# A change to a kernel

A Trainium2 kernel in Tile. Each change is traced through the code before it is run; then its result is given, and at the end why.

## The inputs

From the reference program:

~~~python
D_MODEL = 1024
BATCH = 1
SEQ = 128
DEPTH = 2
DEC_BATCH = 1
DEC_SEQ = 512
PAST_LEN = 128
GRID_W = 64
ROPE_BASE = 10000.0
EPS = 1e-6
Q_BLOCK = 128
CHUNK = 128
D_FF = 4 * D_MODEL
N_MOD = 6
H_A = 4
NOPE_A = 64
ROPE_A = 32
V_A = 64
Q_RANK = 256
KV_RANK = 128
H_B = 4
DH_B = 32
H_C = 8
P_C = 64
N_C = 64
G_C = 2
CONV_K = 5
D_INNER = H_C * P_C
CONV_DIM = D_INNER + 2 * G_C * N_C
SPLIT_SIZES = (Q_RANK, KV_RANK, ROPE_A, H_B * 2 * DH_B, H_B * 2 * DH_B, H_B * 2 * DH_B, D_INNER, CONV_DIM, 2 * H_C)
D_IN_PROJ = sum(SPLIT_SIZES)
MIX_WIDTH = H_A * V_A + H_B * 2 * DH_B + D_INNER
kernel_name = 'hybrid_mla_diff_ssd_flow_step'
~~~

The reference program's inputs, by name, type and shape:

~~~text
x_prompt: float32 [1, 128, 1024]
x_sample: float32 [1, 512, 1024]
cache_mla_ckv: float32 [1, 2, 128, 128]
cache_mla_krope: float32 [1, 2, 128, 32]
cache_diff_k: float32 [1, 2, 128, 4, 64]
cache_diff_v: float32 [1, 2, 128, 4, 64]
state_ssm: float32 [1, 2, 2, 8, 64, 64]
c: float32 [1, 1024]
c_ctx: float32 [1024]
norm1_g: float32 [2, 1024]
norm2_g: float32 [2, 1024]
w_ada: float32 [2, 1024, 6144]
b_ada: float32 [2, 6144]
w_in: float32 [2, 1024, 2480]
w_out: float32 [2, 1024, 1024]
mla_q_norm_g: float32 [2, 256]
mla_kv_norm_g: float32 [2, 128]
w_uq: float32 [2, 256, 384]
w_ukv: float32 [2, 128, 512]
mla_qk_norm_q: float32 [2, 96]
mla_qk_norm_k: float32 [2, 96]
diff_q_norm_g: float32 [2, 32]
diff_k_norm_g: float32 [2, 32]
diff_lq1: float32 [2, 32]
diff_lk1: float32 [2, 32]
diff_lq2: float32 [2, 32]
diff_lk2: float32 [2, 32]
diff_subln_g: float32 [2, 64]
ssm_conv_w: float32 [2, 5, 768]
ssm_conv_b: float32 [2, 768]
ssm_A_log: float32 [2, 2, 8]
ssm_dt_bias: float32 [2, 2, 8]
ssm_D: float32 [2, 8]
ssm_norm_g: float32 [2, 512]
w_ff1: float32 [2, 1024, 4096]
w_ff2: float32 [2, 4096, 1024]
~~~

## The kernel

This version passes the check below. Parts that the changes do not touch are left out, as marked.

~~~python
import contextlib
import math
from contextlib import ExitStack
import numpy as np
import concourse.bass as bass
import concourse.bacc as bacc
import concourse.tile as tile
from concourse import mybir
from concourse.bass_utils import run_bass_kernel_spmd
F32 = mybir.dt.float32
F32R = mybir.dt.float32r
AF = mybir.ActivationFunctionType
ALU = mybir.AluOpType
AX = mybir.AxisListType
PSUM = bass.MemoryType.PSUM
MARK = None
P = 128
D = 1024
KD = D // P
NCTX = 128
NLAT = 512
T = NCTX + NLAT
NT = T // P
HT = T // 2
DEPTH = 2
EPS = 1e-6
D_FF = 4096
GRID_W = 64
H_A, NOPE, ROPE, V_A = 4, 64, 32, 64
QK_A = NOPE + ROPE
H_B, DH = 4, 32
H_C, P_C, N_C, G_C, CONV_K = 8, 64, 64, 2, 5
D_INNER = H_C * P_C
C_CQ, C_CKV, C_KR, C_DQ, C_DK, C_DV, C_Z, C_XBC, C_DT = 0, 256, 384, 416, 672, 928, 1184, 1696, 2464
VEC = {}
ROW = {}
def _table(tab, items):
    off = 0
    for name, n in items:
        tab[name] = (off, n)
        off += n
    return off
NVEC = _table(VEC, [("g1", 8), ("g2", 8), ("bada", 48), ("gq", 2), ("gkv", 1), ("convw", 30), ("convb", 6), ("gsub", 1), ("gssm", 4)])
NROW = _table(ROW, [("qkq", 96), ("qkk", 96), ("dqg", 32), ("dkg", 32), ("lq1", 32), ("lk1", 32), ("lq2", 32),
                    ("lk2", 32), ("alog", 16), ("dtb", 16), ("dd", 8)])
UNIT = {}
def _units():
    items = []
    for nm_ in ("dq", "dk"):
        for hf in range(2):
            items.append((f"{nm_}{hf}", 4 * 256))
    for hf in range(2):
        items.append((f"dv{hf}", 4 * 272))
    for j in range(6):
        items.append((f"xbc{j}", 1024))
    for hf in range(2):
        items.append((f"z0{hf}", 4 * 256))
    for hf in range(2):
        items.append((f"z1{hf}", 4 * 288))
    for j in range(3):
        items.append((f"c{j}", 1024))
    items.append(("wuq", 2 * 384))
    items.append(("wukv", 512))
    for m in range(8):
        items.append((f"wo1_{m}", 6 * 128))
    for h in range(2):
        items.append((f"wo2_{h}", 4 * 2 * 128))
    for q in range(4):
        for m in range(8):
            items.append((f"f1_{q}_{m}", 1024))
        for m in range(8):
            items.append((f"f2_{q}_{m}", 1024))
    return items
NW = _table(UNIT, _units())
SLOT = 1152
GW = T + 2
ADA_T = [(0, 5)] + [(1, j) for j in (1, 0, 2, 3, 4, 5)]
NG, NX, NXS = 44, 7, 8
NWR, NWH, NWL = 2, 3, 2
def build(nc, tc, a, ctx):
    vec, act, pool, pe = nc.vector, nc.scalar, nc.gpsimd, nc.tensor
    cp = ctx.enter_context(tc.tile_pool(name="cp", bufs=1))
    sp = ctx.enter_context(tc.tile_pool(name="sp", bufs=1))
    wp = ctx.enter_context(tc.tile_pool(name="wp", bufs=3))
    psp = ctx.enter_context(tc.tile_pool(name="psp", bufs=1, space=PSUM))
    dp = ctx.enter_context(tc.tile_pool(name="dp", bufs=1, space=bass.MemoryType.DRAM))
    def mark(s):
        if MARK:
            MARK(nc, s)
    @contextlib.contextmanager
    def after(ins):
        with ExitStack() as st_:
            for i_ in ins:
                st_.enter_context(tc.issue_after(i_.ins))
            yield
    def ahead(n):
        return tc.high_priority(offset=n) if n else contextlib.nullcontext()
    uid = [0]
    def nm(s):
        uid[0] += 1
        return f"{s}_{uid[0]}"
    def size(shape):
        n = 1
        for s in shape[1:]:
            n *= s
        return n
    def G(shape, dt=F32, name="g"):
        assert size(shape) <= GW, shape
        return sp.tile(list(shape), dt, tag="G", name=nm(name), bufs=NG)
    def X(shape, dt=F32, name="t"):
        assert size(shape) <= 648, shape
        return sp.tile(list(shape), dt, tag="X", name=nm(name), bufs=NX)
    def Y(shape, dt=F32, name="t"):
        assert size(shape) <= 512, shape
        return sp.tile(list(shape), dt, tag="Y", name=nm(name), bufs=NXS)
    def S(shape, tag, bufs=2, dt=F32):
        return sp.tile(list(shape), dt, tag=tag, name=nm(tag), bufs=bufs)
    def PA(name="pa"):
        return psp.tile([P, 2, 512], F32, tag="pa", name=nm(name), bufs=2)
    def PB(name="pb"):
        return psp.tile([P, 512], F32, tag="pb", name=nm(name), bufs=3)
    def PF(name="pf"):
        return psp.tile([P, 512], F32, tag="pf", name=nm(name), bufs=1)
    def f(ap):
        return ap.bitcast(F32)
    class Part:
        def __init__(self, gen, n, front=0):
            self.gen, self.n, self.k, self.live, self.front = gen, n, 0, True, front
        def step(self):
            try:
                with ahead(self.front):
                    next(self.gen)
                self.k += 1
            except StopIteration:
                self.live = False
    def weave(need, *more):
        parts = list(need) + list(more)
        while any(p.live for p in need):
            e = min((p for p in parts if p.live), key=lambda p: (p.k + 0.5) / p.n)
            e.step()
    class Lag:
        def __init__(self, n):
            self.n, self.q = n, []
        def add(self, fn):
            self.q.append(fn)
            while len(self.q) > self.n:
                self.q.pop(0)()
        def flush(self):
            while self.q:
                self.q.pop(0)()
                yield
    def skewed(gens):
        live, gens = [], list(gens)
        while gens or live:
            if gens:
                live.append(gens.pop(0))
            for g in list(live):
                if next(g, live) is live:
                    live.remove(g)
                yield
    masksr = cp.tile([P, 5, P], F32R, name="masksr")
    identr = cp.tile([P, P], F32R, name="identr")
    ident, ones = f(identr), f(masksr[:, 4])
    never = cp.tile([P, 2, P], F32R, name="never")
    blk2 = cp.tile([P, 2], F32, name="blk2")
    kinds = cp.tile([P, 13], F32, name="kinds")
    vecs = cp.tile([P, DEPTH, NVEC], F32, name="vecs")
    sc = cp.tile([P, KD, 2], F32, name="sc")
    sct = cp.tile([P, KD, 2], F32, name="sct")
# ... lines 170 to 172 left out
    xsave = dp.tile([P, KD, T], F32, name="xsave")
    def load_x(src, k, q=nc.sync):
        x[k] = G([P, T], name="x")
        q.dma_start(x[k], src[:, k])
    pool.memset(ones, 1.0)
    mhalf = cp.tile([P, 32], F32, name="mhalf")
    pool.memset(mhalf, -0.5)
    M_LF, M_LB, M_SF, M_SB = range(4)
    def V(l, name, i=0, n=1):
        o = VEC[name][0] + i
        return vecs[:, l, o:o + n]
# ... lines 184 to 186 left out
    def rsqrt(v, n):
        r = S([P, n], f"r{n}", 4)
        pool.tensor_tensor(out=r, in0=v, in1=mhalf[:, :n], op=ALU.pow)
        return r
    def raw_weights(l, name):
        off, n = UNIT[name]
        raw = wp.tile([P, SLOT], F32, tag="wr", name=nm("wr"), bufs=NWR)
        nc.sync.dma_start(raw[:, :n], a["W"][l, :, off:off + n])
        return raw
    def split(raws, n, eng=vec):
        hi = wp.tile([P, SLOT], F32R, tag="wh", name=nm("wh"), bufs=NWH)
        lo = wp.tile([P, SLOT], F32R, tag="wl", name=nm("wl"), bufs=NWL)
        w = n // len(raws)
        for i, r in enumerate(raws):
            cs = slice(i * w, (i + 1) * w)
            act.copy(out=hi[:, cs], in_=r[:, :w])
            eng.tensor_tensor(out=lo[:, cs], in0=r[:, :w], in1=f(hi[:, cs]), op=ALU.subtract)
        return hi, lo
    class Weights:
        def __init__(self, l, names, ahead, raws={}):
            self.l, self.names, self.ahead, self.raws, self.made = l, names, ahead, raws, {}
            self.pos = 0
        def __call__(self, name):
            end = min(self.names.index(name) + 1 + self.ahead, len(self.names))
            while self.pos < end:
                n = self.names[self.pos]
                raws = self.raws.get(n) or [raw_weights(self.l, n)]
                self.made[n] = split(raws, UNIT[n][1], pool if n in ON_POOL else vec)
                self.pos += 1
            return self.made[name]
    def evac_split(hi, lo, src):
        act.copy(out=hi, in_=src)
        vec.tensor_tensor(out=lo, in0=src, in1=f(hi), op=ALU.subtract)
    def halves(ps):
        return [(ps[:, h, :HT], slice(h * HT, (h + 1) * HT)) for h in range(2)]
    def fm(outs, hi, lo, xh, xl, ks, first, last):
        for i, k in enumerate(ks):
            wh, wl = hi[:, i * P:(i + 1) * P], lo[:, i * P:(i + 1) * P]
            for w, xx, s, e in ((wh, xh, k == first, False), (wh, xl, False, False), (wl, xh, False, k == last)):
                for o, ts in outs:
                    pe.matmul(o, w, xx[k][:, ts], start=s, stop=e)
    def fm_unit(hi, lo, xh, xl, cut=None):
        ps = PA("fm")
        fm((cut or halves)(ps), hi, lo, xh, xl, range(KD), 0, KD - 1)
        return ps
    PIECES = ((0, 0, 128, 0, 0), (0, 128, 320, 128, 1), (1, 0, 320, 320, 1))
    v2 = lambda t_: t_.rearrange("p (h t) -> p h t", h=2)
    mods = [cp.tile([P, 6, KD, 2], F32, name=f"mod{l}") for l in range(DEPTH)]
    amul = [cp.tile([P, 2, KD, 2], F32, name=f"amul{l}") for l in range(DEPTH)]
    shh = [cp.tile([P, 2, KD, 2], F32R, name=f"shh{l}") for l in range(DEPTH)]
    shl = [cp.tile([P, 2, KD, 2], F32R, name=f"shl{l}") for l in range(DEPTH)]
    def ada_finish(l, j, ps, ms=slice(0, KD)):
        n = ms.stop - ms.start
        b = V(l, "bada", j * 8 + ms.start, n)
        vec.tensor_tensor(out=mods[l][:, j, ms], in0=ps, in1=b.unsqueeze(2).to_broadcast([P, n, 2]), op=ALU.add)
        if j in (1, 4):
            g = V(l, "g1" if j == 1 else "g2", ms.start, n)
            vec.scalar_tensor_tensor(out=amul[l][:, j // 4, ms], in0=mods[l][:, j, ms], scalar=1.0,
                                     in1=g.unsqueeze(2).to_broadcast([P, n, 2]), op0=ALU.add, op1=ALU.mult)
        if j in (0, 3):
            evac_split(shh[l][:, j // 3, ms], shl[l][:, j // 3, ms], mods[l][:, j, ms])
    sch = cp.tile([P, KD, 4], F32R, name="sch")
    scz = cp.tile([P, KD, 4], F32R, name="scz")
# ... lines 250 to 253 left out
    class AdaPE:
        def __init__(self, l, j, on_pool):
            self.l, self.j, self.n, self.raws, self.on_pool = l, j, 0, [], on_pool
        def fetch(self):
            h = len(self.raws) // KD
            for k in range(KD):
                self.raws.append(G([P, 512], name="war"))
                c = self.j * 1024 + h * 512
                nc.sync.dma_start(self.raws[-1], a["w_ada"][k * P:(k + 1) * P, c:c + 512])
        def step(self, n=1):
            for _ in range(n):
                if self.n == 2 * KD:
                    return
                h, k = divmod(self.n, KD)
                if k == 0:
                    self.ps = PB("adap")
                raw = self.raws[self.n]
                hi, lo = Y([P, 512], F32R, name="wah"), Y([P, 512], F32R, name="wal")
                act.copy(out=hi, in_=raw)
                (pool if self.n in self.on_pool else vec).tensor_tensor(out=lo, in0=raw, in1=f(hi), op=ALU.subtract)
                pe.matmul(self.ps[:4], sch[:, k, :], hi, start=(k == 0), stop=False)
                pe.matmul(self.ps[:4], scz[:, k, :], lo, start=False, stop=(k == KD - 1))
                self.n += 1
                if k == KD - 1:
                    self.half(h)
        def half(self, h):
            pt = PB("adat")
            row = X([4, 512], name="adarow")
            act.copy(out=row, in_=self.ps[:4])
            for m in range(4):
                pe.transpose(pt[:, 4 * m:4 * m + 4], row[:, m * P:(m + 1) * P], ident[:4, :4])
            p4 = pt[:, :16].rearrange("p (m q v) -> p m q v", q=2, v=2)
            sm = S([P, 4, 2], "adah", 2)
            act.copy(out=sm, in_=p4[:, :, 1])
            vec.tensor_tensor(out=sm, in0=p4[:, :, 0], in1=sm, op=ALU.add)
            ada_finish(self.l, self.j, sm, slice(4 * h, 4 * h + 4))
    def ada_dve(l, j):
        def fetch(i):
            qr, k2 = divmod(i, 4)
            raw = Y([P, 2, 256], name="wa")
            nc.sync.dma_start(raw, a["w_ada"][k2 * 256:(k2 + 1) * 256, j * 1024 + qr * 256:j * 1024 + (qr + 1) * 256]
                              .rearrange("(k p) c -> p k c", p=P))
            return raw
        pt = S([P, 8, 2], "adapt", 2)
        raws = [fetch(0), fetch(1)]
        def columns(qr, acc):
            pp = PB("adad")
            for m in range(2):
                for v in range(2):
                    c = 2 * m + v
                    pe.matmul(pp[:, c:c + 1], acc[:, v, m * P:(m + 1) * P], ones[:, 0:1], start=True, stop=True)
            act.copy(out=pt[:, qr * 2:qr * 2 + 2], in_=pp[:, :4].rearrange("p (m v) -> p m v", v=2))
# ... lines 306 to 333 left out
        yield
    def ada_all(items):
        for l, j in items:
            for _ in ada_dve(l, j):
                mark("fill")
                yield
                mark("fill")
    def ada_rows(items):
        mark("fill")
        row = [[Y([P, 512], name="crow") for _ in range(2)] for _ in range(2)]
# ... lines 344 to 351 left out
        def fetch(i):
            l, j, m, h = units[i]
            raw = Y([P, 512], name="wa")
            nc.sync.dma_start(raw, a["w_adaT"][ADA_T.index((l, j)), m, :, h * 512:(h + 1) * 512])
            return raw
# ... lines 357 to 378 left out
    class Norm:
        def __init__(self, early=True):
            self.zh, self.zl, self.early = [], [], early
        def square(self, k, eng=pool):
            sq = X([P, T], name="nsq")
            if self.early:
                act.activation(out=sq, in_=x[k], func=AF.Square)
            else:
                pool.tensor_tensor(out=sq, in0=x[k], in1=x[k], op=ALU.mult)
            if k == 0:
                self.acc = sq
            else:
                eng.tensor_tensor(out=self.acc, in0=self.acc, in1=sq, op=ALU.add)
# ... lines 392 to 404 left out
        def rows(self):
            pss = PB("nss")
            for t in range(NT):
                ts = slice(t * P, (t + 1) * P)
                pe.matmul(pss[:, t:t + 1], self.acc[:, ts], ones[:, 0:1], start=True, stop=True)
            v = S([P, NT], "v5", 2)
            vec.tensor_scalar(out=v, in0=pss[:, :NT], scalar1=1.0 / D, scalar2=EPS, op0=ALU.mult, op1=ALU.add)
            self.r = rsqrt(v, NT)
        def spread(self):
            R = S([P, T], "nR", 1)
            for t0, t1 in ((0, 4), (4, 5)):
                pr = PB("nrb")
                for t in range(t0, t1):
                    o = (t - t0) * P
                    pe.matmul(pr[:, o:o + P], self.r[:, t:t + 1].to_broadcast([P, P]), ident, start=True, stop=True)
                act.copy(out=R[:, t0 * P:t1 * P], in_=pr[:, :(t1 - t0) * P])
            self.R = R
        def out(self, ps):
            fl = ps.rearrange("p h t -> p (h t)")
            t_ = (X if self.early else G)([P, T], name="un")
            vec.tensor_tensor(out=v2(t_), in0=fl[:, 2:1022].rearrange("p (h t) -> p h t", h=2)[:, :, :HT],
                              in1=v2(self.R), op=ALU.mult)
            if not self.early:
                return t_, None
            b = S([P, 2], "bsh", 3)
            act.copy(out=b, in_=ps[:, 0, 0:2])
            return t_, b
    def residual(l, j, m, ps, hs=(0, 1)):
        for h, c0, c1, t0, v in PIECES:
            if h in hs:
                n = c1 - c0
                src = ps[:, h, c0:c1] if len(hs) == 2 else ps[:, c0:c1]
                vec.scalar_tensor_tensor(out=x[m][:, t0:t0 + n], in0=src, scalar=mods[l][:, j, m, v:v + 1],
                                         in1=x[m][:, t0:t0 + n], op0=ALU.mult, op1=ALU.add)
    def zhalves(ps, c=0):
        return [(ps[:, 0, c:HT + 2], slice(c, HT + 2)), (ps[:, 1, :HT], slice(HT + 2, T + 2))]
    def first_units(W, names, nrm, then=None, late=None):
        ps = [PA("fm") for _ in names]
# ... lines 443 to 457 left out
    def load_rows(l):
        rows = S([P, NROW], "rows", 1)
        nc.sync.dma_start(rows, a["rows"][l])
        return rows
    def mixing(l, nrm, fill, late=None, raws={}):
        scA, scB = QK_A ** -0.5, DH ** -0.5
        W = Weights(l, ["xbc0", "xbc1", "xbc2", "xbc3", "dv0", "dv1", "xbc4", "xbc5"] + ORDER, 0 if late else 1, raws)
        rows = load_rows(l) if l else rows0
        def R(name, i=0, n=None):
            o, m = ROW[name]
            return rows[:, o + i:o + i + (m if n is None else n)]
# ... lines 469 to 474 left out
        def padded(ps, z=None):
# ... lines 476 to 500 left out
            def finish():
                mark(f"{l}xbc")
                th = X([P, 648], name="cth")
                act.activation(out=th[:, :644], in_=cv[:, :644], func=AF.Tanh)
                so = G([P, T], name="xs")
                for o, c, n in ((0, 0, NCTX), (NCTX, NCTX + 4, NLAT)):
                    vec.scalar_tensor_tensor(out=so[:, o:o + n], in0=th[:, c:c + n], scalar=1.0, in1=cv[:, c:c + n],
                                             op0=ALU.add, op1=ALU.mult)
                xs[j] = so
# ... lines 510 to 529 left out
        W.ahead = 1
# ... lines 531 to 538 left out
        ps = [PA("fm") for _ in range(2)]
# ... lines 540 to 579 left out
        def tables(gname, off, tag):
            tcg = S([P, NT, 32], tag + "c", 1)
            tsg = S([P, NT, 32], tag + "s", 1)
            g = R(gname, off, 32)
            pool.tensor_tensor(out=tcg, in0=ropec, in1=g.unsqueeze(1).to_broadcast([P, NT, 32]), op=ALU.mult)
            for hv in range(2):
                for pr_ in range(2):
                    d0, s0 = 16 * hv + 8 * pr_, 16 * hv + 8 * (1 - pr_)
                    pool.tensor_tensor(out=tsg[:, :, d0:d0 + 8], in0=ropes[:, :, d0:d0 + 8],
                                       in1=g[:, s0:s0 + 8].unsqueeze(1).to_broadcast([P, NT, 8]), op=ALU.mult)
            return tcg, tsg
# ... lines 591 to 607 left out
        TP = ((0, 1), (2, 3), (4,))
# ... lines 609 to 682 left out
        for _ in parts:
# ... lines 684 to 736 left out
                        def later(h=h, i=i, key=key, n=n, box=box):
                            mark(lab)
                            pt = PB("stkT")
                            for m in range(2):
                                for t in range(n):
                                    c = (2 * m + t) * P
                                    pe.matmul(pt[:96, c:c + P], box[:, t, m], identr, start=True, stop=True)
                            st_ = G([96, 2, 2, P], F32R, name="stk")
                            act.copy(out=st_[:, :, :n], in_=pt[:96].rearrange("p (m t c) -> p m t c", m=2, t=2)[:, :, :n])
                            stacks[h, key, i] = st_
# ... lines 747 to 783 left out
        def projections():
            for what in PORDER:
                if what == "z":
                    yield from gate(0, ["z00", "z01"], 256)
                    yield from gate(1, ["z10", "z11"], 288)
                elif what == "dq":
                    yield from dqk(["dq0", "dq1"], tq, qB, False)
                elif what == "dk":
                    yield from dqk(["dk0", "dk1"], tk, kB, True)
                else:
                    yield from lowrank()
        mCh, mCl = [], []
        def ssd():
            lab = f"{l}ssd"
            mark(lab)
            NB = NT * 16
# ... lines 800 to 827 left out
            def transposed(c):
                ptx = PB("xT")
                for j in range(4):
                    pe.transpose(ptx[:, j * P:(j + 1) * P], xs[j][:, chunk(c)], ident)
                xtm[c] = G([P, 512], name="xtm")
                act.copy(out=xtm[c], in_=ptx)
                ptb = PB("bT")
                pe.transpose(ptb[:, :P], bT[:, chunk(c)], ident)
                bps[c] = Y([P, P], name="bp")
                act.copy(out=bps[c], in_=ptb[:, :P])
# ... lines 838 to 903 left out
            def weighted(c):
                xw = []
                for g in range(2):
                    xw.append(Y([P, 2, 4, 64], name="xw"))
                    for d in range(2):
                        pool.tensor_tensor(out=xw[g][:, d], in0=xtm[c][:, g * 256:(g + 1) * 256].rearrange("p (h q) -> p h q", h=4),
                                           in1=wst[:, c, d * 8 + g * 4:d * 8 + g * 4 + 4].unsqueeze(2).to_broadcast([P, 4, 64]),
                                           op=ALU.mult)
                return xw
            def states(c, xw):
                mark(lab)
                pst = PB("st")
                for g in range(2):
                    gs = slice(g * 64, g * 64 + 64)
                    pe.matmul(pst[gs], bps[c][:, gs], xw[g].rearrange("p d h q -> p (d h q)"), start=True, stop=True)
                st[c] = G([P, 512], name="st")
                act.copy(out=st[c], in_=pst)
# ... lines 921 to 952 left out
            def begin(c):
                mark(lab)
                cbm[c] = Y([P, 2, P], name="cbm")
                for g in range(2):
                    gs = slice(g * 64, g * 64 + 64)
                    pcb = PB("cb")
                    pe.matmul(pcb[:, :P], bT[gs, chunk(c)], cT[gs, chunk(c)], start=True, stop=True)
                    act.copy(out=cbm[c][:, g], in_=pcb[:, :P])
# ... lines 961 to 976 left out
            def diag(c, g):
                mark(lab)
                if g == 0:
                    py[c] = PF("yd")
                for h in range(4):
                    os_ = slice((g * 4 + h) * 64, (g * 4 + h) * 64 + 64)
                    pe.matmul(py[c][:, os_], eg[c, g][:, h], xtm[c][:, os_], start=True, stop=True)
# ... lines 984 to 1005 left out
            def gated(c):
                mark(lab)
                y = ys[c]
                sq = X([P, 512], name="ysq")
                ss = S([P, 1], "yss", 2)
                act.activation(out=sq, in_=y, func=AF.Square, accum_out=ss)
                vv = S([P, 1], "yvv", 2)
                vec.tensor_scalar(out=vv, in0=ss, scalar1=1.0 / D_INNER, scalar2=EPS, op0=ALU.mult, op1=ALU.add)
                r = rsqrt(vv, 1)
                act.activation(out=y, in_=y, func=AF.Copy, scale=r)
# ... lines 1016 to 1042 left out
            mCl.extend(G([P, T], F32R, name="mCl") for _ in range(4))
            def out(pt, j, src, ts):
                g_ = V(l, "gssm", j)
                act.activation(out=mCh[j][:, ts], in_=src, func=AF.Copy, scale=g_)
                vec.scalar_tensor_tensor(out=mCl[j][:, ts], in0=src, scalar=g_, in1=f(mCh[j][:, ts]),
                                         op0=ALU.mult, op1=ALU.subtract)
# ... lines 1049 to 1064 left out
        def qk_finish(xn, t, gname, tabs, out):
            g = R(gname, 0, NOPE)
            vec.tensor_tensor(out=out[:, :, :NOPE], in0=xn[:, :, :NOPE],
                              in1=g.unsqueeze(1).to_broadcast([P, 4, NOPE]), op=ALU.mult)
            tmp = X([P, 4, 32], name="ropetmp")
            rope_add(out[:, :, NOPE:], xn[:, :, NOPE:], tabs, t, 4, tmp)
# ... lines 1071 to 1171 left out
        KT = [2, 3, 4, 5, 1]
        def softmax(ps_view, ov, two, su):
            nb = S([P, 1], "nb", 4)
            with ahead(A_MAX):
                vec.tensor_reduce(out=nb, in_=ps_view, axis=AX.XY if two else AX.X, op=ALU.max, negate=True)
            with ahead(A_EXP):
                act.activation(out=ov, in_=ps_view, func=AF.Exp, bias=nb, accum_out=su)
        def pv(probs, vt, h, evac, lab):
            pc_ = [None] * 5
            for i in range(6):
                mark(lab)
                if i < 5:
                    pt_ = PB("pT")
                    with ahead(A_PT):
                        for q in range(4):
                            pe.transpose(pt_[:, q * P:(q + 1) * P], probs[q][:, i * P:(i + 1) * P], ident)
                        pc_[i] = Y([P, 512], name="pT")
                        act.copy(out=pc_[i], in_=pt_)
                if i:
                    if i == 1:
                        po = PB("po")
                    kt = KT[i - 1]
                    for q in range(4):
                        pe.matmul(po[:, q * 64:(q + 1) * 64], pc_[i - 1][:, q * P:(q + 1) * P],
                                  vt[kt // 2][:, kt % 2, h],
                                  start=(i == 1 and q == 0), stop=(i == 5 and q == 3))
                if i == 5:
                    evac(po[:, :256].rearrange("p (t d) -> p t d", d=64))
                yield
        def pv_ctx(probs, vt, evac, lab):
            mark(lab)
            pt_ = PB("pTc")
            for h in range(4):
                pe.transpose(pt_[:, h * P:(h + 1) * P], probs[h], ident)
            pc_ = Y([P, 512], name="pT")
            act.copy(out=pc_, in_=pt_)
            yield
            mark(lab)
            po = PB("poc")
            for h in range(4):
                pe.matmul(po[:, h * 64:(h + 1) * 64], pc_[:, h * P:(h + 1) * P], vt[0][:, 0, h],
                          start=True, stop=True)
            evac(po[:, :256].rearrange("p (h d) -> p h d", d=64))
            yield
        def turned(o, j, scale=None):
            mixh[j], mixl[j] = G([P, T], F32R, name="mixh"), G([P, T], F32R, name="mixl")
            for t0, t1 in ((0, 4), (4, 5)):
                pt_ = PB("oT")
                for t in range(t0, t1):
                    pe.transpose(pt_[:, (t - t0) * P:(t - t0 + 1) * P], o[:, t], ident)
                ts = slice(t0 * P, t1 * P)
                src = pt_[:, :(t1 - t0) * P]
                if scale is None:
                    evac_split(mixh[j][:, ts], mixl[j][:, ts], src)
                else:
                    act.activation(out=mixh[j][:, ts], in_=src, func=AF.Copy, scale=scale)
                    vec.scalar_tensor_tensor(out=mixl[j][:, ts], in0=src, scalar=scale, in1=f(mixh[j][:, ts]),
                                             op0=ALU.mult, op1=ALU.subtract)
        def attention(scores_ctx, scores, make_pv_ctx, make_pv, lab, close=None):
            live = []
            def pvstep(n):
                while n and live:
                    try:
                        next(live[0])
                        n -= 1
                    except StopIteration:
                        live.pop(0)
            fins = []
            def finish(n):
                for _ in range(n):
                    fins.pop(0)()
            cprobs = []
            prev = None
            for h in range(4):
                probs = []
                for qi in range(4):
                    mark(lab)
                    n = len(fins)
                    pr, fin_ = scores(h, qi + 1)
                    fins.append(fin_)
                    probs.append(pr)
                    finish(n)
                    if qi == 0 and prev is not None:
                        live.append(make_pv(h - 1, prev))
                        pvstep(1 if len(live) > 1 else 0)
                    else:
                        pvstep(PVS[qi])
                    if qi == 1:
                        mark(lab)
                        if h == 0:
                            cpr = Y([P, 4, P], name="cprob")
                        fins.append(scores_ctx(h, cpr[:, h]))
                        cprobs.append(cpr[:, h])
                    yield
                prev = probs
            finish(len(fins))
            live.append(make_pv_ctx(cprobs))
            pvstep(2)
            if close:
                live.append(close(0))
            live.append(make_pv(3, prev))
            if close:
                live.append(close(1))
            while live:
                pvstep(1)
                yield
        mixh, mixl = {}, {}
        su0 = S([P, NT, H_B], "su0", 1)
        def diff_combine(pr0, pr1, t, h, su1):
            s0 = su0[:, t, h:h + 1]
            r = S([P, 1], "rs2", 4)
            with ahead(A_CMB):
                vec.reciprocal(out=r, in_=su1)
                vec.scalar_tensor_tensor(out=r, in0=r, scalar=nlam, in1=s0, op0=ALU.mult, op1=ALU.mult)
                vec.tensor_scalar(out=pr1, in0=pr1, scalar1=r, scalar2=None, op0=ALU.mult)
                pool.tensor_tensor(out=pr0, in0=pr0, in1=pr1, op=ALU.add)
        oB = []
        def att_b():
            lab = f"{l}attB"
            oB.extend(G([P, NT, P], name="oB") for _ in range(2))
            def pair(o):
                return o.rearrange("p t (h d) -> p t h d", d=64)
            def need(h):
                while (h, 0, 2) not in stacks:
                    p_stack.step()
            def maps(h, t, ps2, pr):
                su1 = S([P, 1], "su2", 4)
                for m in range(2):
                    softmax(ps2[m], pr[m], False, su1 if m else su0[:, t, h:h + 1])
                return lambda: diff_combine(pr[0], pr[1], t, h, su1)
            def scores_ctx(h, out):
                ps = PA("scBc")
                for m in range(2):
                    pe.matmul(ps[:, m, :P], stacks[h, 0, 0][:, m, 0], stacks[h, 1, 0][:, m, 0], start=True, stop=True)
                return maps(h, 0, [ps[:, m, :P] for m in range(2)], [out, X([P, P], name="cprob1")])
            def scores(h, q):
# ... lines 1308 to 1310 left out
                for m in range(2):
                    ps = PA("scB").rearrange("p h t -> p (h t)")
                    w = stacks[h, 0, q // 2][:, m, q % 2]
                    for c, k_ in ((0, stacks[h, 1, 1][:, m]), (256, stacks[h, 1, 2][:, m]), (512, stacks[h, 1, 0][:, m, 1:2])):
                        k_ = k_.rearrange("p t c -> p (t c)")
                        with ahead(A_SCB):
                            pe.matmul(ps[:, c:c + k_.shape[-1]], w, k_, start=True, stop=True)
                    ps2.append(ps[:, :T])
                return pr[0], maps(h, q, ps2, pr)
            def ev_ctx(po):
                for j in range(2):
                    act.copy(out=pair(oB[j])[:, 0], in_=po[:, 2 * j:2 * j + 2])
            def ev(h):
                return lambda po: act.copy(out=pair(oB[h // 2])[:, 1:, h % 2], in_=po)
            yield from attention(scores_ctx, scores, lambda pr: pv_ctx(pr, vB, ev_ctx, lab),
                                 lambda h, pr: pv(pr, vB, h, ev(h), lab), lab)
        def sub_norm(pr_):
# ... lines 1328 to 1346 left out
            yield
        def att_a():
            lab = f"{l}attA"
            mark(lab)
            oA = [G([P, NT, 2, 64], name="oA") for _ in range(2)]
            suA = S([P, NT, H_A], "suA", 1)
            def scores_ctx(h, out):
                ps = PB("scAc")
                pe.matmul(ps[:, :P], qA[0][:, h], kA[0][:, h], start=True, stop=True)
                softmax(ps[:, :P], out, False, suA[:, 0, h:h + 1])
                return lambda: None
            def scores(h, q):
                p_ = G([P, T], name="prob")
                ps = PA("scA").rearrange("p h t -> p (h t)")
                for i, kt in enumerate(KT):
                    with ahead(A_SCA):
                        pe.matmul(ps[:, i * P:(i + 1) * P], qA[q][:, h], kA[kt][:, h], start=True, stop=True)
                softmax(ps[:, :T], p_, False, suA[:, q, h:h + 1])
                return p_, lambda: None
            def ev_ctx(po):
                r = S([P, 4], "rsA", 4)
                vec.reciprocal(out=r, in_=suA[:, 0])
                for j in range(2):
                    hs = slice(2 * j, 2 * j + 2)
                    vec.tensor_tensor(out=oA[j][:, 0], in0=po[:, hs], in1=r[:, hs].unsqueeze(2).to_broadcast([P, 2, 64]),
                                      op=ALU.mult)
            def ev(h):
                def go(po):
                    r = S([P, 4], "rsA", 4)
                    vec.reciprocal(out=r, in_=suA[:, 1:, h])
                    vec.tensor_tensor(out=oA[h // 2][:, 1:, h % 2], in0=po, in1=r.unsqueeze(2).to_broadcast([P, 4, 64]),
                                      op=ALU.mult)
                return go
            def close(j):
                mark(lab)
                turned(oA[j].rearrange("p t h d -> p t (h d)"), j)
                yield
            yield from attention(scores_ctx, scores, lambda pr: pv_ctx(pr, vA, ev_ctx, lab),
                                 lambda h, pr: pv(pr, vA, h, ev(h), lab), lab, close)
        def wo1():
            lab = f"{l}wo"
            xsrc = a["xT"] if l == 0 else xsave
            load_x(xsrc, 0)
            for m in range(KD):
                if m + 1 < KD:
                    load_x(xsrc, m + 1)
                for hf in range(2):
                    mark(lab)
                    hi, lo = W(f"wo1_{m}")
                    ps = PF("wo1")
                    ts = slice(hf * HT, (hf + 1) * HT)
                    fm([(ps[:, :HT], ts)], hi, lo, [None] * 2 + [mixh[2], mixh[3]] + mCh, [None] * 2 + [mixl[2], mixl[3]] + mCl,
                       range(2, 8), 2, 7)
                    residual(l, 2, m, ps, (hf,))
                    yield
        def pace(n):
            fill.k, fill.n = 0, n
        pace(FILL[0])
        ps_ssd, ps_proj = Part(ssd(), N_SSD, A_SSD), Part(projections(), N_PROJ)
        weave([ps_proj], ps_ssd, fill)
        p_b, p_pa = Part(att_b(), N_ATTB, A_ATTB), Part(prep_a(), N_PREP, A_PREP)
        ps_ssd.k, ps_ssd.n = 0, N_TAIL
        p_stack = Part(stack(), N_STACK, A_STACK)
        while (0, 0, 2) not in stacks:
            p_stack.step()
        pace(FILL[1])
        weave([p_b, p_pa, ps_ssd], p_stack, fill)
        p_s = Part(sub_all(sub_norm), N_SUB, A_SUB)
        p_a, p_w = Part(att_a(), N_ATTA, A_ATTA), Part(wo1(), N_WO1)
        pace(FILL[2])
        weave([p_s], p_a, fill)
        weave([p_a, p_w], fill)
        while fill.live:
            fill.step()
        nrm2 = Norm()
        for h in range(2):
            for mi in range(4):
                mark(f"{l}wo")
                m = 4 * h + mi
                hi, lo = W(f"wo2_{h}")
                ps = PA("wo2")
                fm(halves(ps), hi[:, 2 * mi * P:], lo[:, 2 * mi * P:], [mixh[0], mixh[1]], [mixl[0], mixl[1]], range(2), 0, 1)
                residual(l, 2, m, ps)
                mark(f"{l}norm2")
                nrm2.scaled(l, 1, m)
                nrm2.square(m)
        return nrm2
    def sub_all(sub_norm):
        gens = [sub_norm(0), sub_norm(1)]
        for i in range(3):
            for g in gens:
                next(g)
                yield
    N_TAIL = 16
    FF0 = (1, 1, 1, 1, 1, 1, 1, 1)
    FF1 = (1, 0, 1, 0, 1, 0, 1, 0)
    FF2 = range(8)
    AP1, AP0 = (1, 4), ()
    FILL = (.01, 9, 18)
    ROWS_POOL = (1, 2)
    ADA_DVE = ((1, 4, 7), (1, 4, 7))
    CONV_POOL = ()
    ON_POOL = {f"xbc{j}" for j in range(2, 6)} | {"dv0", "dv1"}
    LATE = (0, 0, 0, 0, 2, 4, 5, 5)
    N_STACK = 48
    N_SSD = 34
    N_PROJ = 28
    N_ATTB = 24
    N_PREP = 56
    N_ATTA = 24
    N_WO1 = 16
    N_SUB = 28
    A_MAX = 0
    A_EXP = 0
    A_SCB = 0
    A_SCA = 0
    A_PT = 0
    A_CMB = 0
    A_ATTB = 0
    A_PREP = 0
    A_STACK = 0
    A_ATTA = 0
    A_SUB = 0
    A_SSD = 0
    PVS = (1, 2, 1, 2)
    PORDER = ("dq", "c", "dk", "z")
    names_of = {"z": ["z00", "z01", "z10", "z11"], "dq": ["dq0", "dq1"], "dk": ["dk0", "dk1"], "c": ["c0", "c1", "c2"]}
    ORDER = [n for w in PORDER for n in names_of[w]] + [f"wo1_{m}" for m in range(8)] + ["wo2_0", "wo2_1"]
    def feed_forward(l, nrm, fill):
        names = []
        for q in range(4):
            names += [f"f1_{q}_{m}" for m in range(8)] + [f"f2_{q}_{m}" for m in range(8)]
        W = Weights(l, names, 1)
        nxt = Norm()
        mark(f"{l}ff")
        ready = first_units(W, names[:2], nrm)
        for q in range(4):
            uh, ul = [], []
            for m in range(8):
                mark(f"{l}ff")
                ps = ready.pop(0) if ready else fm_unit(*W(f"f1_{q}_{m}"), nrm.zh, nrm.zl, zhalves)
                t_, b = nrm.out(ps)
                rl = X([P, T], name="relu")
                act.activation(out=rl[:, :NCTX], in_=t_[:, :NCTX], func=AF.Relu, bias=b[:, 0:1])
                act.activation(out=rl[:, NCTX:], in_=t_[:, NCTX:], func=AF.Relu, bias=b[:, 1:2])
                u = X([P, T], name="u2")
                vec.tensor_tensor(out=u, in0=rl, in1=rl, op=ALU.mult)
                h_, l_ = G([P, T], F32R, name="uh"), G([P, T], F32R, name="ul")
                evac_split(h_, l_, u)
                uh.append(h_)
                ul.append(l_)
                for _ in range(FF0[m] if q == 0 else FF1[m]):
                    fill.step()
            for m in range(8):
                mark(f"{l}ff")
                ps = fm_unit(*W(f"f2_{q}_{m}"), uh, ul)
                residual(l, 5, m, ps)
                if q == 3:
                    nc.sync.dma_start(a["yT"][:, m] if l == DEPTH - 1 else xsave[:, m], x[m])
                    if l + 1 < DEPTH:
                        mark(f"{l + 1}norm1")
                        nxt.scaled(l + 1, 0, m)
                        nxt.square(m)
                if m in FF2:
                    fill.step()
        while fill.live:
            fill.step()
        return nxt
    mark("start")
# ... lines 1516 to 1519 left out
    for h in range(2):
        first.fetch()
        for n_ in ("xbc0", "xbc1") if h == 0 else ():
            for i in range(2):
                raws0[n_].append(G([P, 512], name="wr0"))
                o = UNIT[n_][0] + i * 512
                nc.sync.dma_start(raws0[n_][i], a["W"][0, :, o:o + 512])
        for k in range(4 * h, 4 * h + 4):
            load_x(a["xT"], k)
        if h == 0:
            rows0 = load_rows(0)
    mk = X([P, 4, P], name="masks")
    nc.sync.dma_start(mk, a["masks"])
    nc.sync.dma_start(blk2, a["blk2"])
    nc.sync.dma_start(kinds, a["kinds"])
    raws0.update({n_: [raw_weights(0, n_)] for n_ in ("xbc2", "xbc3")})
    second.fetch()
    second.fetch()
    nrm = Norm(False)
    act.copy(out=identr, in_=id_)
    first.step(8)
    for k in range(4):
        nrm.scaled(0, 0, k)
        if k == 1:
            last = nrm.last
    with after(last):
        for k in range(4):
            first.step(2)
            nrm.square(k, vec)
    for k in range(4, 8):
# ... lines 1550 to 1556 left out
    for l in range(DEPTH):
        f0 = Part(ada_all([(0, 2), (0, 3), (0, 4)]) if l == 0 else iter(()), 1)
        n2 = mixing(l, nrm, f0, *((second, raws0) if l == 0 else ()))
        f1 = Part(ada_rows(ADA_T) if l == 0 else iter(()), 57)
        nrm = feed_forward(l, n2, f1)
def _pack(w_in, w_uq, w_ukv, w_out, w_ff1, w_ff2):
    def km(w):
        return w.reshape(w.shape[0] // P, P, w.shape[1]).transpose(1, 0, 2)
    out = np.empty((DEPTH, P, NW), np.float32)
    for l in range(DEPTH):
        def put(name, arr):
            o, n = UNIT[name]
            out[l, :, o:o + n] = arr.reshape(P, n)
        wi = km(w_in[l])
        for hf in range(2):
            ks = slice(4 * hf, 4 * hf + 4)
            put(f"dv{hf}", np.concatenate([wi[:, ks, C_DV:C_DV + 256], wi[:, ks, C_DT:C_DT + 16]], axis=2))
            put(f"dq{hf}", wi[:, ks, C_DQ:C_DQ + 256])
            put(f"dk{hf}", wi[:, ks, C_DK:C_DK + 256])
            put(f"z0{hf}", wi[:, ks, C_Z:C_Z + 256])
            put(f"z1{hf}", np.concatenate([wi[:, ks, C_Z + 256:C_Z + 512], wi[:, ks, C_KR:C_KR + 32]], axis=2))
        for j in range(6):
            put(f"xbc{j}", wi[:, :, C_XBC + j * P:C_XBC + (j + 1) * P])
        for j in range(3):
            put(f"c{j}", wi[:, :, C_CQ + j * P:C_CQ + (j + 1) * P])
        put("wuq", km(w_uq[l]))
        put("wukv", w_ukv[l])
        wo = km(w_out[l])
        f1 = km(w_ff1[l])
        f2 = km(w_ff2[l])
        for m in range(8):
            put(f"wo1_{m}", wo[:, 2:8, m * P:(m + 1) * P])
        for h in range(2):
            put(f"wo2_{h}", wo[:, 0:2, h * 512:(h + 1) * 512].reshape(P, 2, 4, P).transpose(0, 2, 1, 3))
        for q in range(4):
            for m in range(8):
                put(f"f1_{q}_{m}", f1[:, :, (q * 8 + m) * P:(q * 8 + m + 1) * P])
                put(f"f2_{q}_{m}", f2[:, q * 8:q * 8 + 8, m * P:(m + 1) * P])
    return out
def _shape_consts():
    t = np.arange(P)
    masks = np.stack([t[:, None] <= t[None, :], t[:, None] >= t[None, :], t[:, None] > t[None, :], t[:, None] < t[None, :]],
                     axis=1).astype(np.float32)
    half = ROPE // 2
    freqs = 10000.0 ** (-np.arange(0, half, 2, dtype=np.float64) / half)
    n = np.arange(NLAT)
    ar = (n // GRID_W)[:, None] * freqs
    ac = (n % GRID_W)[:, None] * freqs
    c = np.ones((T, 32))
    s = np.zeros((T, 32))
    c[NCTX:] = np.concatenate([np.cos(ar), np.cos(ar), np.cos(ac), np.cos(ac)], axis=1)
    s[NCTX:] = np.concatenate([-np.sin(ar), np.sin(ar), -np.sin(ac), np.sin(ac)], axis=1)
    lay = lambda x: np.ascontiguousarray(x.astype(np.float32).reshape(NT, P, 32).transpose(1, 0, 2))
    blk2 = np.stack([t < 64, t >= 64], axis=1).astype(np.float32)
    kd, hd = (t // 8) % 4, t % 8
    kinds = np.concatenate([(kd % 2 == 0)[:, None], (kd % 2 == 1)[:, None], (kd < 2)[:, None], (kd >= 2)[:, None],
                            -1.0 * (kd >= 2)[:, None], hd[:, None] == np.arange(8)[None, :]], axis=1).astype(np.float32)
    return dict(kinds=kinds, ident=np.eye(P, dtype=np.float32), masks=masks, ropec=lay(c), ropes=lay(s), blk2=blk2)
def host_inputs(i):
    c_ = np.ascontiguousarray
    fm = lambda v: v.reshape(DEPTH, -1, P).transpose(0, 2, 1)
    arr = {}
    x = np.concatenate([i["x_prompt"][0], i["x_sample"][0]], axis=0)
    arr["xT"] = c_(x.reshape(T, KD, P).transpose(2, 1, 0))
    cc = np.stack([i["c_ctx"], i["c"][0]], axis=0)
    arr["cT"] = c_(cc.reshape(2, KD, P).transpose(2, 1, 0))
    ad = i["w_ada"].reshape(DEPTH, D, 6, KD, P)
    arr["w_ada"] = c_(i["w_ada"][0, :, :5 * D])
    arr["w_adaT"] = c_(np.stack([ad[l, :, j].transpose(1, 2, 0) for l, j in ADA_T]))
    arr["W"] = _pack(i["w_in"], i["w_uq"], i["w_ukv"], i["w_out"], i["w_ff1"], i["w_ff2"])
    cw = i["ssm_conv_w"].reshape(DEPTH, CONV_K, 6, P).transpose(0, 3, 2, 1).reshape(DEPTH, P, 30)
    gsub = np.concatenate([i["diff_subln_g"]] * 2, axis=1)[:, :, None]
    arr["vecs"] = c_(np.concatenate([fm(i["norm1_g"]), fm(i["norm2_g"]), fm(i["b_ada"]), fm(i["mla_q_norm_g"]),
                                     fm(i["mla_kv_norm_g"]), cw, fm(i["ssm_conv_b"]), gsub, fm(i["ssm_norm_g"])], axis=2))
    row = np.concatenate([i["mla_qk_norm_q"], i["mla_qk_norm_k"], i["diff_q_norm_g"], i["diff_k_norm_g"],
                          i["diff_lq1"], i["diff_lk1"], i["diff_lq2"], i["diff_lk2"],
                          i["ssm_A_log"].reshape(DEPTH, 16), i["ssm_dt_bias"].reshape(DEPTH, 16), i["ssm_D"]], axis=1)
    arr["rows"] = c_(np.broadcast_to(row[:, None, :], (DEPTH, P, NROW)))
    arr["cdk"] = c_(i["cache_diff_k"][0].reshape(DEPTH, P, 256))
    arr["cdv"] = c_(i["cache_diff_v"][0].reshape(DEPTH, P, 256))
    arr["ckr"] = c_(i["cache_mla_krope"][0])
    arr["cckvT"] = c_(i["cache_mla_ckv"][0].transpose(0, 2, 1))
    st = i["state_ssm"][0].reshape(DEPTH, 2, 2, 4, P_C, N_C)
    arr["h0"] = c_(st.transpose(0, 2, 5, 1, 3, 4).reshape(DEPTH, P, 512))
    arr.update(_shape_consts())
    return arr
OUTS = {"yT": (P, KD, T), "o_ckv": (DEPTH, P, P), "o_kr": (DEPTH, P, 32), "o_dk": (DEPTH, P, 256),
        "o_dv": (DEPTH, P, 256), "o_st": (DEPTH, P, 512)}
def host_outputs(r):
    y = r["yT"].transpose(2, 1, 0).reshape(T, D)
    st = r["o_st"].reshape(DEPTH, 2, N_C, 2, 4, P_C).transpose(0, 3, 1, 4, 5, 2).reshape(1, DEPTH, 2, H_C, P_C, N_C)
    c_ = np.ascontiguousarray
    return (c_(y[None, :NCTX]), c_(y[None, NCTX:]), c_(r["o_ckv"][None]), c_(r["o_kr"][None]),
            c_(r["o_dk"].reshape(1, DEPTH, P, H_B, 2 * DH)), c_(r["o_dv"].reshape(1, DEPTH, P, H_B, 2 * DH)), c_(st))
def program(arrays):
    nc = bacc.Bacc("TRN2", target_bir_lowering=False, num_devices=1)
    a = {}
    for name, x in arrays.items():
        a[name] = nc.dram_tensor(f"in_{name}", x.shape, mybir.dt.from_np(x.dtype), kind="ExternalInput").ap()
    for name, shape in OUTS.items():
        a[name] = nc.dram_tensor(f"out_{name}", shape, F32, kind="ExternalOutput").ap()
    with tile.TileContext(nc, schedule_with_timeline_sim=True) as tc, ExitStack() as ctx:
        build(nc, tc, a, ctx)
    return nc
def kernel(**inputs):
    arrays = host_inputs({k: np.asarray(v) for k, v in inputs.items()})
    nc = program(arrays)
    r = run_bass_kernel_spmd(nc, [{f"in_{k}": v for k, v in arrays.items()}], core_ids=[0])
    return host_outputs({k: r.results[0][f"out_{k}"] for k in OUTS})
~~~

## The check

Each version is built for the chip and then run in the instruction-level simulator with its race detector on. The run must end, and the outputs must be finite and agree with the reference within bounds. A version can fail by a data race, a semaphore race, a deadlock, NaN or inf, wrong values, a read of memory that it has not written, or a refusal by the build. The simulator fills memory that was never written with NaN and refuses most reads of bytes that still belong to an earlier tile. Tile gives a tile its slot at its first write; tiles of one tag take their slots in the order in which the code first writes them, while other ready work may be reordered; a deadlock over slots is found when the kernel is built.

## Change 1, to the kernel above

~~~diff
--- before.py
+++ after.py
@@ -61,10 +61,11 @@
         items.append((f"c{j}", 1024))
     items.append(("wuq", 2 * 384))
     items.append(("wukv", 512))
-    for m in range(8):
-        items.append((f"wo1_{m}", 6 * 128))
-    for h in range(2):
-        items.append((f"wo2_{h}", 4 * 2 * 128))
+    for m in range(4):
+        items.append((f"woc_{m}", 2 * 4 * 128))
+    for n in ("wob", "wo2"):
+        for h in range(2):
+            items.append((f"{n}_{h}", 4 * 2 * 128))
     for q in range(4):
         for m in range(8):
             items.append((f"f1_{q}_{m}", 1024))
@@ -1383,21 +1384,22 @@
                 yield
             yield from attention(scores_ctx, scores, lambda pr: pv_ctx(pr, vA, ev_ctx, lab),
                                  lambda h, pr: pv(pr, vA, h, ev(h), lab), lab, close)
-        def wo1():
+        def wo_part(name, per, ks, xh, xl, src, store):
             lab = f"{l}wo"
-            xsrc = a["xT"] if l == 0 else xsave
-            load_x(xsrc, 0)
+            mark(lab)
+            load_x(src, 0)
             for m in range(KD):
                 if m + 1 < KD:
-                    load_x(xsrc, m + 1)
+                    load_x(src, m + 1)
                 for hf in range(2):
                     mark(lab)
-                    hi, lo = W(f"wo1_{m}")
+                    hi, lo = W(f"{name}_{m // per}")
+                    c = (m % per) * len(ks) * P
                     ps = PF("wo1")
-                    ts = slice(hf * HT, (hf + 1) * HT)
-                    fm([(ps[:, :HT], ts)], hi, lo, [None] * 2 + [mixh[2], mixh[3]] + mCh, [None] * 2 + [mixl[2], mixl[3]] + mCl,
-                       range(2, 8), 2, 7)
+                    fm([(ps[:, :HT], slice(hf * HT, (hf + 1) * HT))], hi[:, c:], lo[:, c:], xh, xl, ks, ks[0], ks[-1])
                     residual(l, 2, m, ps, (hf,))
+                    if hf and store:
+                        nc.sync.dma_start(xsave[:, m], x[m])
                     yield
         def pace(n):
             fill.k, fill.n = 0, n
@@ -1410,9 +1412,15 @@
         while (0, 0, 2) not in stacks:
             p_stack.step()
         pace(FILL[1])
-        weave([p_b, p_pa, ps_ssd], p_stack, fill)
+        weave([ps_ssd], p_b, p_pa, p_stack, fill)
+        while l == 0 and fill.k < 9:
+            fill.step()
+        done = p_b.k / p_b.n
+        p_c = Part(wo_part("woc", 2, range(4), mCh, mCl, a["xT"] if l == 0 else xsave, True), N_WOC / (1 - done))
+        p_c.k = done * p_c.n
+        weave([p_b, p_pa, p_c], p_stack, fill)
         p_s = Part(sub_all(sub_norm), N_SUB, A_SUB)
-        p_a, p_w = Part(att_a(), N_ATTA, A_ATTA), Part(wo1(), N_WO1)
+        p_a, p_w = Part(att_a(), N_ATTA, A_ATTA), Part(wo_part("wob", 4, range(2, 4), mixh, mixl, xsave, False), N_WO1)
         pace(FILL[2])
         weave([p_s], p_a, fill)
         weave([p_a, p_w], fill)
@@ -1455,6 +1463,7 @@
     N_PREP = 56
     N_ATTA = 24
     N_WO1 = 16
+    N_WOC = 16
     N_SUB = 28
     A_MAX = 0
     A_EXP = 0
@@ -1471,7 +1480,7 @@
     PVS = (1, 2, 1, 2)
     PORDER = ("dq", "c", "dk", "z")
     names_of = {"z": ["z00", "z01", "z10", "z11"], "dq": ["dq0", "dq1"], "dk": ["dk0", "dk1"], "c": ["c0", "c1", "c2"]}
-    ORDER = [n for w in PORDER for n in names_of[w]] + [f"wo1_{m}" for m in range(8)] + ["wo2_0", "wo2_1"]
+    ORDER = [n for w in PORDER for n in names_of[w]] + [f"woc_{m}" for m in range(4)] + ["wob_0", "wob_1", "wo2_0", "wo2_1"]
     def feed_forward(l, nrm, fill):
         names = []
         for q in range(4):
@@ -1585,9 +1594,11 @@
         f1 = km(w_ff1[l])
         f2 = km(w_ff2[l])
         for m in range(8):
-            put(f"wo1_{m}", wo[:, 2:8, m * P:(m + 1) * P])
+            if m % 2 == 0:
+                put(f"woc_{m // 2}", wo[:, 4:8, m * P:(m + 2) * P].reshape(P, 4, 2, P).transpose(0, 2, 1, 3))
         for h in range(2):
-            put(f"wo2_{h}", wo[:, 0:2, h * 512:(h + 1) * 512].reshape(P, 2, 4, P).transpose(0, 2, 1, 3))
+            for n, k in (("wob", 2), ("wo2", 0)):
+                put(f"{n}_{h}", wo[:, k:k + 2, h * 512:(h + 1) * 512].reshape(P, 2, 4, P).transpose(0, 2, 1, 3))
         for q in range(4):
             for m in range(8):
                 put(f"f1_{q}_{m}", f1[:, :, (q * 8 + m) * P:(q * 8 + m + 1) * P])
~~~

### Trace

1. The diff, hunk by hunk.
- `_units`: the `wo1_m` units (8 of 768 columns) and `wo2_h` (2 of 1024) become `woc_0..3`, `wob_0..1` and `wo2_0..1`, 1024 columns each.
- `wo1()` becomes `wo_part(name, per, ks, xh, xl, src, store)`. It uses tag "G" for x, "pf" for PSUM, tags wr/wh/wl for weights, and DRAM tile `xsave` as load source and as store target.
- Phase 1: the weave is cut in two. The first part ends with `ps_ssd`. Then come forced fill steps at layer 0, then a part `p_c` ("woc") woven with `p_b` and `p_pa`.
- Phase 2: `p_w` becomes the "wob" part over `mixh[2], mixh[3]`, loading from `xsave`.
- `N_WOC = 16` and a new `ORDER`.
- `_pack`: new layouts.

2. Unit table. Before, the region was 8·768 + 2·1024 = 8192 columns. Now it is 4·1024 + 2·1024 + 2·1024 = 8192, so `NW` is unchanged. Each unit is 1024 wide and `SLOT` is 1152, so `raw[:, :n]` and `split` stay inside the tile.

3. Does the host layout match the column offset `c`? For woc, `wo[:, 4:8, m*P:(m+2)*P].reshape(P, 4, 2, P).transpose(0, 2, 1, 3)` gives (P, output block, k, 128).
- The kernel takes `c = (m % 2) * 4 * 128`, which is 0 or 512, and `fm` adds `i*P` for i = 0..3. The last read is columns 896..1023.
- Output m = 5 uses woc_2, packed at m = 4, with c = 512: its second block, output 5.
- For wob, (P, 4, 2, P) is indexed by `c = (m % 4) * 256`; m = 7 reads wob_1 columns 768..1023, k rows 2 and 3. wo2 keeps its form.

The indices agree.

4. Operands of `fm`. For woc, `ks = range(4)` indexes `mCh[k]`; the old list `[None]*2 + [mixh[2], mixh[3]] + mCh` with `range(2, 8)` also reached entries 0..3 of `mCh`. For wob, `mixh` is a dict and keys 2 and 3 are read, as before.

`first = ks[0]` and `last = ks[-1]` put start on the first matmul and stop on the last of each group. The output is `ps[:, :HT]`, 320 fp32 = 1280 bytes, inside one 2 KiB bank; the Trainium skill's PSUM page has the first matmul clear the bits and the rest accumulate. Each group has its own `PF` tile, so no second group opens in that bank.

5. Is the result still the sum? woc does x += mod·(C part) and stores x; wob reloads x and does x += mod·(B part); wo2 adds the A part. The three cover k 4..7, 2..3 and 0..1 once each. The gate multiplies each part linearly, so only rounding changes.

6. Does the store carry both halves? `if hf and store:` stands after `residual(..., (hf,))` with hf = 1. Pieces 0 and 1 are half 0 (tokens 0..319) and piece 2 is half 1 (320..639). The store of `x[m]` follows all three writes in the code, so Tile orders it after them.

7. `xsave` ordering. At layer 0, woc loads `a["xT"]` and stores block m; wob's `load_x(xsave, m)` comes after p_c has ended, because the weave needs `p_c` live to its end. At layer 1, woc reads block m (written by `feed_forward` at layer 0), then overwrites the same block, then wob reads it.

The DMA page of the Trainium skill warns that two DMAs on one queue are not ordered and that the later one must wait on the earlier one's semaphore. `xsave` is a `dp` tile, so its RAW and WAR pairs are tracked and such waits are generated. All eight blocks are stored before they are read.

8. Are the `mCh` and `mCl` writes done before woc reads them? The first weave has `need = [ps_ssd]` and ends only when ssd has stopped. `p_c` is made after that, so every write to mC comes first in the code. "pf" has one slot, shared among others with `py[c] = PF("yd")`; all of ssd's uses of it are traced earlier, so none of ssd's releases that woc's PF waits for depends on woc.

9. Who writes `mods[0][:, 2]` before woc's residual? Fill runs `ada_all([(0, 2), (0, 3), (0, 4)])`. In phase 0, `FILL[0] = .01` gives a key of 50, so fill is not chosen. Phase 1 paces 9 steps, and the new `while l == 0 and fill.k < 9` forces all nine before woc.

How many yields one `ada_dve` has is left out. The constants 9 and 18 for one and two items fit nine each, and the last printed line of that generator is `yield`, after its work. No gap shows in the printed lines. Fill holds three items at layer 0, so it should still be live at nine; at layer 1 the loop is skipped, and `mods[1]` is filled during the first feed-forward.

10. `N_WOC / (1 - done)`: can `done` be 1? `p_b.n` is 24 and `p_b.k` advances at about 24/16 per ssd tail step. A tail of about 16 steps would bring `p_b.k` near 24, and exactly 24 would divide by zero at build. The length of the tail depends on how much of ssd ran beside `projections`, whose yields are left out. This remains a narrow risk.

11. Weight slots. `W("woc_0")` also splits woc_1 (`ahead` 1); `W("woc_3")` splits wob_0, which stays held until phase 2 just as wo1_0 was held through phase 1. If `prep_a` holds a wl slot, can woc_1 lock with `NWL = 2`? woc_0's readers need only mC, PF and x, all free to run, so woc_0 is released and woc_1 takes its slot. The same chain serves woc_2, woc_3 and wob_0. What `prep_a` splits is left out. In phase 2, wob_1, wo2_0 and wo2_1 follow with each predecessor finished.

12. "G" slots, 44. woc adds about two x tiles live at a time (`x[m]`, `x[m+1]`), each released after its store, while the stacks, probabilities and eight mC tiles are held. Against that, ssd's own transient tiles are gone by then, and mC leaves before att_a allocates its tiles. The full sum needs left-out lines, so a slot deadlock is possible but not shown. In phase 2 the pressure falls by eight tiles.

13. Weighing. Packing, indices, accumulation flags and store order all close on printed lines. Among the unseen counts that remain are how many yields one `ada_dve` has, G slots during late att_b, and `done` reaching exactly 1. None is certain. The riskiest new access is wob's reload of `xsave`, closed by the weave that needs `p_c` to finish and by Tile's tracking of the `dp` tile. The forecast is a pass, with a slot deadlock as the main alternative.

Verdict before the run: it passes the check (chance of passing: 73 in 100).

### Result

The version passed the check.

## Why change 1 passed

A near version read memory that it had not written, or went out of bounds:

~~~text
RuntimeError: Attempt to read data for sbuf tensor mod0_86 (id: 15) accessed memory that's uninitialized
~~~

From that version to this one:

~~~diff
--- before.py
+++ after.py
@@ -1414,4 +1414,6 @@
         pace(FILL[1])
         weave([ps_ssd], p_b, p_pa, p_stack, fill)
+        while l == 0 and fill.k < 9:
+            fill.step()
         done = p_b.k / p_b.n
         p_c = Part(wo_part("woc", 2, range(4), mCh, mCl, a["xT"] if l == 0 else xsave, True), N_WOC / (1 - done))
~~~

The most fragile place is the gate operand of the moved output projection. `residual(l, 2, m, ps, (hf,))` reads `mods[l][:, 2, m]`. At layer 0 the generator in `fill`, `ada_all([(0, 2), (0, 3), (0, 4)])`, writes that row.

Before the change, `wo1()` was created only after `weave([p_b, p_pa, ps_ssd], p_stack, fill)`, and `wo1()` was first stepped after `weave([p_s], p_a, fill)` as well, so `fill` had passed item (0, 2) by then, as the passing run shows. Now the first weave ends as soon as `ps_ssd` does. `fill`, paced to 9, may then have taken fewer than nine steps.

`while l == 0 and fill.k < 9: fill.step()` traces the missing steps before `p_c` exists. The near version differs by exactly these two lines and stopped on uninitialized `mod0_86`. The message names the tensor, not the reader; the layer 0 woc `residual` is the likely one.

The deciding rule comes from the code and the message: Tile tracks dependences through accesses in traced order, so a write traced after its reader cannot supply it. That nine steps cover item (0, 2) rests partly on left-out lines of `ada_dve`, and the pass supports it. At layer 1 the skip is safe: `ada_rows(ADA_T)` is drained by `while fill.live` in layer 0's `feed_forward`.

On a chip. No chip run of this version is shown, and a pass in the simulator leaves that open.

The trace in hindsight. Step 9 decided it: it asked who writes `mods[0][:, 2]` before woc reads it, and closed on the forced loop. Its nine yields per item were inferred from 9 and 18, since part of `ada_dve` is left out. Steps 10, 11 and 12 also rested on left-out lines. The pass settles, for this build, that `done` was not exactly 1, that the weight and G slots did not deadlock, and that `fill` reached nine steps. Step 13 nevertheless named the `xsave` reload as the riskiest access; the near run points to the gate row of step 9 instead.

To carry over. When a consumer is moved earlier in a kernel whose generators are interleaved by pace, check that the generator producing each of its operands has been stepped past that write in traced order before the consumer's first read.
